# A change to a kernel

A Trainium2 kernel in raw Bass. Each change is traced through the code before it is run; then its result is given, and at the end why.

## The inputs

From the reference program:

~~~python
D_MODEL = 1024
BATCH = 1
SEQ = 512
DEPTH = 2
MEM_TOKENS = 256
GRID_W = 64
A_HEADS = 4
A_HEAD_DIM = D_MODEL // 8
A_WIDTH = A_HEADS * A_HEAD_DIM
A_CONV = 5
A_CHUNK = 128
B_HEADS = 8
B_HEAD_DIM = D_MODEL // 16
B_WIDTH = B_HEADS * B_HEAD_DIM
NA_ROWS = 8
NA_COLS = 16
C_HEADS = 8
C_HEAD_DIM = D_MODEL // 16
C_WIDTH = C_HEADS * 2 * C_HEAD_DIM
Q_BLOCK = 128
X_HEADS = 4
X_HEAD_DIM = D_MODEL // X_HEADS
FFN_HIDDEN = -(-8 * D_MODEL // (3 * 256)) * 256
ROPE_THETA = 10000.0
LN_EPS = 1e-5
DEEPNORM_ALPHA = (2 * DEPTH) ** 0.25
DEEPNORM_BETA = (8 * DEPTH) ** -0.25
N_EVEN = (DEPTH + 1) // 2
N_ODD = DEPTH // 2
EVEN_IN = 4 * A_WIDTH + 4 * A_HEADS + 3 * B_WIDTH
STATE_NEG = -1e30
HALF = D_MODEL // 2
HGRN_HEADS = 4
HGRN_DIM = HALF // HGRN_HEADS
HGRN_CHUNK = 64
FOX_HEADS = 8
FOX_DIM = HALF // FOX_HEADS
LRU_WIDTH = HALF
LRU_BLOCKS = 8
LRU_BLOCK_DIM = LRU_WIDTH // LRU_BLOCKS
LRU_C = 8.0
CONV_WIDTH = 4
SB_HEADS = 8
SB_DIM = HALF // SB_HEADS
EPS = 1e-5
def setup_inputs(seed=0):
    out = dict(first_inputs(seed))
    for name, value in second_inputs(seed + 1).items():
        if name != "x":
            out[name + "_2"] = value
    return out
def setup_inputs(seed=0):
    import zlib
    import numpy as np
    out = dict(_drawn_inputs(seed))
    spreads = {}
    factors = {'even_rpb': 25.489,
     'odd_lambda': 8.0,
     'odd_subln_g': 8.0,
     'ev_fox_bf_2': 64.0,
     'hgrn_lb_2': 5.585,
     'ev_hgrn_norm_g_2': 33.103,
     'od_conv_b_2': 3.782,
     'od_gate_a_b_2': 63.76,
     'od_gate_x_b_2': 22.004}
    for name, (base, spread) in spreads.items():
        noise = np.random.default_rng([zlib.crc32(name.encode()), seed]).standard_normal(out[name].shape)
        drawn = base * np.exp(spread * noise) if base else spread * noise
        out[name] = __import__('jax').numpy.asarray(drawn.astype(out[name].dtype))
    for name, factor in factors.items():
        out[name] = (out[name] * factor).astype(out[name].dtype)
    return out
~~~

## The kernel

This version passes the check below. Parts that the changes do not touch are left out, as marked.

~~~python
from contextlib import ExitStack
import numpy as np
import concourse.bass as bass
from concourse import mybir
F32 = mybir.dt.float32
F32R = mybir.dt.float32r
ALU = mybir.AluOpType
ACT = mybir.ActivationFunctionType
AX_X = mybir.AxisListType.X
P = 128
D = 1024
S = 512
NT = S // P
KD = D // P
# ... lines 15 to 18 left out
NEG = -1e30
# ... lines 20 to 32 left out
def build(nc, a, out, stages):
    with ExitStack() as ctx:
        sems = {}
        def sem(name):
            sems[name] = ctx.enter_context(nc.semaphore(name))
            return sems[name]
# ... lines 39 to 56 left out
        class Area:
            def __init__(self, region, off=0):
                self.region, self.off = region, off
            def __call__(self, name, shape, dt=F32):
                t = place(name, self.region, self.off, shape, dt)
                size = 4
                for n in shape[1:]:
                    size *= n
                self.off += (size + 31) // 32 * 32
                return t
        x_row = place("x_row", "x_row", 0, [P, NT, D])
        xT_hi = place("xT_hi", "X", 0, [P, KD, S], F32R)
        xT_lo = place("xT_lo", "X", 4 * KD * S, [P, KD, S], F32R)
# ... lines 70 to 82 left out
        rsum = small("rsum", [P, 64])
        rec = small("rec", [P, 64])
# ... lines 85 to 87 left out
        PS = ctx.enter_context(nc.psum_tensor("PS", [P, 8, 512], F32))
# ... lines 89 to 124 left out
        a_o = w("a_o", [P, NT, 512])
# ... lines 126 to 128 left out
        b_v = w("b_v", [P, NT, 512])
        a_row = w("a_row", [P, NT, D])
# ... lines 131 to 142 left out
        rows = a_row[:, :, 512:1024]
        w = Area("W", pre_at)
        rtab23 = w("rtab23", [P, 2, 16, 64])
        w = Area("W", pre_at)
        m_rb01 = w("m_rb01", [P, 2, 2, S])
        w = Area("W", 4 * (8 * S + NT * 4 * 129 + NT * 512 + 4 * S))
        m_rb23 = w("m_rb23", [P, 2, 2, S])
        w = Area("W", 4 * (8 * S + NT * 4 * 129))
        wg = w("wg", [P, 8, 100])
        w = Area("X")
# ... lines 153 to 155 left out
        m_qs2 = w("m_qs2", [P, S])
        mtmp = w("mtmp", [P, S])
        m_e = w("m_e", [P, S])
        m_qs = w("m_qs", [P, S])
# ... lines 160 to 168 stand in the diff
        d_kT = w("d_kT", [P, 8, S])
        d_v = w("d_v", [P, NT, D])
        d_row = w("d_row", [P, NT, D])
        d_cs = w("d_cs", [P, 2, S])
# ... lines 173 to 177 left out
        w = Area("W", 4 * (8 * S + 8 * S + NT * D + NT * D))
        d_sq = w("d_sq", [P, 2, 512])
        d_pt = w("d_pt", [P, 2, 512])
        w = Area("W")
# ... lines 182 to 236 left out
        panel_loaded = [sem(f"panel_loaded{i}") for i in range(NB)]
        panel_hi = sem("panel_hi")
        panel_hi_act = sem("panel_hi_act")
        panel_split = sem("panel_split")
        panel_lo_dve = sem("panel_lo_dve")
        panel_used = sem("panel_used")
        phase = {e: sem(f"phase_{e}") for e in ("pe", "act", "dve")}
        par_loaded = sem("par_loaded")
        x_loaded = [sem(f"x_loaded{t}") for t in range(NT)]
        proj_ready = sem("proj_ready")
        evac_act = sem("evac_act")
        evac_dve = sem("evac_dve")
# ... lines 249 to 256 stand in the diff
        std_ready = sem("std_ready")
        row_ready = sem("row_ready")
        turned = sem("turned")
        hi_ready = sem("hi_ready")
        lo_ready = sem("lo_ready")
        s_ready = sem("s_ready")
        stat_ready = sem("stat_ready")
        exp_done = sem("exp_done")
        p_ready = sem("p_ready")
        pt_psum = sem("pt_psum")
# ... lines 267 to 273 stand in the diff
            counts[name] = counts.get(name, 0) + n
            return counts[name]
        extra = {}
        def S_(name):
            if name not in extra:
                extra[name] = sem(name)
# ... lines 280 to 285 left out
        class Job:
            def __init__(self, kind, eng, name, i):
                self.kind, self.eng, self.name, self.i = kind, eng, name, i
                self.slots = 2 if kind in ("R", "GU") else 1
                self.panels = {"T": 1, "TM": 1, "X": 0}.get(kind, 2)
# ... lines 291 to 330 left out
        for st in stages:
# ... lines 332 to 394 left out
            def step(ins):
                n[0] += 1
                ins.then_inc(s, 1)
                eng.wait_ge(s, n[0])
# ... lines 399 to 412 left out
        def pe_projections(pe, jobs, after=None, extra_job=None, between=None):
# ... lines 414 to 456 left out
        def pe_split(pe, jobs, half, turns=None, bank_free=lambda i: None):
# ... lines 458 to 461 left out
            pe.wait_ge(lo_ready, n_turn["pe"])
# ... lines 463 to 481 left out
        n_turn = {"pe": 0, "act": 0, "dve": 0}
        n_direct = {"act": 0, "dve": 0}
        def pe_turn(pe, src, blocks, bank, wait_rows=None):
            n_turn["pe"] += 1
            if wait_rows is not None:
                pe.wait_ge(row_ready, wait_rows)
            for b in range(blocks):
                m = pe.transpose(PS[:, bank + b // 4, 128 * (b % 4):128 * (b % 4) + 128],
                                 src[:, 128 * b:128 * b + 128], ident)
            m.then_inc(turned, 1)
        def act_turn(act, dst_hi, k0, blocks, bank, t, gain=1.0):
            n_turn["act"] += 1
            act.wait_ge(turned, n_turn["act"] - n_direct["act"])
            for b in range(0, blocks, 4):
                m = act.activation(dst_hi[:, k0 + b:k0 + b + 4, 128 * t:128 * t + 128],
                                   PS[:, bank + b // 4, :].rearrange("p (k c) -> p k c", k=4), ACT.Copy, scale=gain)
            m.then_inc(hi_ready, 1)
        def dve_turn(dve, dst_hi, dst_lo, k0, blocks, bank, t, gain=None):
            n_turn["dve"] += 1
            dve.wait_ge(turned, n_turn["dve"] - n_direct["dve"])
            dve.wait_ge(hi_ready, n_turn["dve"])
            for b in range(0, blocks, 4):
                lo, hi = (dst[:, k0 + b:k0 + b + 4, 128 * t:128 * t + 128] for dst in (dst_lo, dst_hi))
                src = PS[:, bank + b // 4, :].rearrange("p (k c) -> p k c", k=4)
                if gain is None:
                    m = dve.tensor_tensor(lo, src, hi.bitcast(F32), ALU.subtract)
                else:
                    m = dve.scalar_tensor_tensor(out=lo, in0=src, scalar=gain, in1=hi.bitcast(F32),
                                                 op0=ALU.mult, op1=ALU.subtract)
            m.then_inc(lo_ready, 1)
        def act_direct(act, k0, bank, t, values_done):
            n_turn["act"] += 1
            n_direct["act"] += 1
            act.wait_ge(pv_done, values_done)
            act.activation(xT_hi[:, k0:k0 + 4, 128 * t:128 * t + 128],
                           PS[:, bank, :].rearrange("p (k c) -> p k c", k=4), ACT.Copy).then_inc(hi_ready, 1)
        def dve_direct(dve, k0, bank, t):
            n_turn["dve"] += 1
            n_direct["dve"] += 1
            dve.wait_ge(hi_ready, n_turn["dve"])
            lo, hi = (dst[:, k0:k0 + 4, 128 * t:128 * t + 128] for dst in (xT_lo, xT_hi))
            dve.tensor_tensor(lo, PS[:, bank, :].rearrange("p (k c) -> p k c", k=4), hi.bitcast(F32), ALU.subtract)\
                .then_inc(lo_ready, 1)
        cut_panels = [0, 1] + [n + k for i, n in enumerate(last_panel)
                               for k in ((0, 1, 2, 5, 6, 7, 8) if program[i + 1:] and program[i + 1][0][0] == "cross"
                                         else (0, 1, 2)) if n + k < len(panels)]
        dve_cuts = {0: (2, 3)}
        for i, n in enumerate(last_panel[:-1]):
            memory = program[i + 1][0][0] == "cross"
# ... lines 531 to 536 stand in the diff
            if n in cut_panels:
                dve.wait_ge(panel_hi_act, 2 * cut_panels.index(n) + 2)
            else:
                dve.wait_ge(panel_hi, 2 * (n + 1 - sum(k < n for k in cut_panels)))
            cs = slice(512 * quarters[0], 2048)
            dve.tensor_tensor(wlo[b][:, cs], raw[b][:, cs], whi[b][:, cs].bitcast(F32), ALU.subtract)\
                .then_inc(panel_lo_dve, 1)
        def act_cut(act, n):
# ... lines 545 to 547 left out
            for q in range(2):
                cs = slice(1024 * q, 1024 * q + 1024)
                act.activation(whi[b][:, cs], raw[b][:, cs], ACT.Copy).then_inc(panel_hi_act, 1)
# ... lines 551 to 636 left out
        def dve_block_out(dve, step, head, ln_loaded, x_copy=lambda dve, t: None):
# ... lines 638 to 678 left out
        def pe_rows(pe, row, blocks, stored):
            for t in range(NT):
                pe.wait_ge(o_out, stored(t))
                pe_turn(pe, row[:, t, :], blocks, 2 * t)
        def act_rows(act, k0, blocks):
            for t in range(NT):
                act_turn(act, xT_hi, k0, blocks, 2 * t, t)
        def dve_rows(dve, k0, blocks):
            for t in range(NT):
                dve_turn(dve, xT_hi, xT_lo, k0, blocks, 2 * t, t)
        def load_next(act):
            if at_stage[0] + 1 < len(code):
                code[at_stage[0] + 1]["act_load"](act)
        at_stage = [0]
        loads = {}
        def load(act, name, dst, src):
            s = name.rstrip("0123456789") + "_loaded"
            loads[name] = (S_(s), count(s, 16))
            act.dma_start(dst, src).then_inc(S_(s), 16)
        def evacuations(eng, me, jobs, f, after=lambda j: None):
# ... lines 699 to 702 left out
                    f(j).then_inc(done, 1)
                    after(j)
        class Units:
            lag = 3
# ... lines 707 to 712 stand in the diff
                self.group, self.s_free, self.p, self.pt, self.last_of = group, s_free, p, pt, last_of
                self.u0 = counts.get("units", 0)
                self.g0 = counts.get("groups", 0)
                self.groups = group(n - 1) + 1
                count("units", n)
                if not direct:
                    count("groups", self.groups)
            def ps(self, u):
                return self.s_banks[u % len(self.s_banks)]
            def ptb(self, u):
                return self.pt_banks[u % 2]
            def ob(self, u):
                return self.o_banks[self.group(u) % len(self.o_banks)]
        def pe_units(pe, A, scores, values, weights_ready, scored=0, free_banks=lambda u: None):
            nS = len(A.s_banks)
            opened = set()
            for i in range(A.n + A.lag + 1):
                for u in range(i, min(i + A.together, A.n) if i % A.together == 0 else i):
                    if u < scored:
                        continue
                    if u >= nS:
                        pe.wait_ge(A.s_free, A.u0 + u - nS + 1)
                    for m in scores(u, A.ps(u)):
                        m.then_inc(s_ready, 1)
                if A.lag <= i < A.n + A.lag:
# ... lines 738 to 740 left out
                    if u >= 2:
                        pe.wait_ge(pt_sb, A.u0 + u - 1)
                    for k in range(A.nk(u)):
                        m = pe.transpose(PS[:, A.ptb(u), 128 * k:128 * k + 128], A.p(u)[:, 128 * k:128 * k + 128], ident)
                    m.then_inc(pt_psum, 1)
                if i > A.lag:
                    u = i - A.lag - 1
                    pe.wait_ge(pt_sb, A.u0 + u + 1)
                    g = A.group(u)
                    if g not in opened:
                        opened.add(g)
                        if g >= len(A.o_banks):
                            if A.direct:
                                pe.wait_ge(lo_ready, n_turn["pe"] + g - len(A.o_banks) + 1)
                            else:
                                pe.wait_ge(o_out, A.g0 + g - len(A.o_banks) + 1)
                    if A.direct:
                        if u % 2 == 0:
                            continue
                        for k in range(A.nk(u)):
                            for v in (u - 1, u):
# ... lines 762 to 764 left out
                                if k == A.nk(v) - 1:
                                    m.then_inc(pv_done, 1)
# ... lines 767 to 772 left out
                    m.then_inc(pv_done, 1)
        def act_units(act, A, exps, more=lambda u: None, begun=0):
            for i in range(A.n + A.lag):
                if i >= A.lag:
                    u = i - A.lag
                    act.wait_ge(pt_psum, A.u0 + u + 1)
                    if u >= A.pts:
                        act.wait_ge(pv_done, A.u0 + u - A.pts + 1)
                    w = 128 * A.nk(u)
                    act.activation(A.pt(u)[:, 0:w], PS[:, A.ptb(u), 0:w], ACT.Copy).then_inc(pt_sb, 1)
                    more(u)
                if begun <= i < A.n:
                    exps(i)
        def dve_units(dve, A, stats_, store, prepare=None):
            todo, to_prepare = [], []
            behind = A.behind
            for i in range(A.n + behind + 1):
                if i < A.n:
                    stats_(i)
                    if A.last_of(i):
                        todo.append((i, A.group(i)))
                        to_prepare.append((i, A.group(i)))
                while prepare and to_prepare and (to_prepare[0][0] + behind - 1 <= i or i >= A.n):
                    u, g = to_prepare.pop(0)
                    dve.wait_ge(pv_done, A.u0 + u + 1)
                    prepare(g)
                while todo and (todo[0][0] + behind <= i or i >= A.n):
                    u, g = todo.pop(0)
                    dve.wait_ge(pv_done, A.u0 + u + 1)
                    m = store(g, A.ob(u))
                    if not A.direct:
# ... lines 804 to 811 stand in the diff
        def stage_cross(st, jobs):
            l = st[1]
            mem = a["mem"]
            A = Units(NT * 4, lambda u: MT, [0, 1, 2, 3], [4, 5], [6, 7], lambda u: u // 2, exp_done,
                      lambda u: c_p[:, u % 3, :], lambda u: c_pt[:, u % 2, :], lambda u: u % 2 == 1)
            def act_load(act):
# ... lines 818 to 820 left out
            def memory_pe(pe):
                pe.wait_ge(*loads[f"mem{l}"])
                first = n_turn["pe"] - NT
                for t in range(MT):
                    pe.wait_ge(lo_ready, first + t + 1)
                    pe_turn(pe, mem_row[:, t, :], KD, 2 * t)
# ... lines 827 to 832 left out
            def head_pe(pe, turns):
                pe.wait_ge(lo_ready, n_turn["pe"])
# ... lines 835 to 871 left out
            def dve(dve, step):
# ... lines 873 to 875 left out
                def stat(u):
                    dve.wait_ge(s_ready, A.u0 + u + 1)
                    dve.tensor_reduce(nmx[:, u:u + 1], PS[:, A.ps(u), 0:MEM], AX_X, ALU.max, negate=True)\
                        .then_inc(stat_ready, 1)
# ... lines 880 to 887 left out
            def pe(pe):
                pe_projections(pe, late)
                pe.wait_ge(lo_ready, n_turn["pe"])
                pe_projections(pe, q_jobs)
                def scores(u, bank):
                    t, h = u // 4, u % 4
                    if t == 0:
                        pe.wait_ge(evac_act, q_jobs[h].done[1])
                    for k in range(2):
                        m = pe.matmul(PS[:, bank, 0:MEM], c_qT[:, 2 * h + k, 128 * t:128 * t + 128], c_kT[:, 2 * h + k, :],
                                      start=k == 0, stop=k == 1, skip_group_check=True)
                    return [m]
                def values(u, k):
# ... lines 901 to 907 left out
        UNITS = NF // 2 - 1
# ... lines 909 to 911 left out
        def stage_ffn(st, jobs):
            f = stage_no["ffn"]
            stage_no["ffn"] += 1
            g0 = UNITS * f
# ... lines 916 to 961 left out
            def act(act, step):
                def hi(q):
                    u, k = divmod(q, 7)
                    g = g0 + u
                    if k in (0, 3, 5):
                        act.wait_ge(*loaded(u, {0: 0, 3: 2, 5: 3}[k]))
                    else:
                        act.wait_ge(t_done, 4 * g + {1: 1, 2: 2, 6: 3, 4: 4}[k])
                    if q >= 4:
                        act.wait_ge(u_prod, 7 * g0 + q - 3)
                    act.activation(ring_hi[q % 4][1][:, :, :], source(u, k)[0][:, :, :], ACT.Copy).then_inc(b_hi, 1)
                def sum_to_hi(i):
                    act.wait_ge(sums, 4 * f + (1, 2, 3, 4)[i])
                    src = (sum_lo[0][0][:, :, :], sum_lo[1][0][:, :, :], x32[:, k_high, low], sum_lo[2][0][:, :, :])[i]
                    dst = (sum_hi[0][1][:, :, :], sum_hi[1][1][:, :, :], xT_hi[:, k_low, high], sum_hi[2][1][:, :, :])[i]
                    act.activation(dst, src, ACT.Copy).then_inc(sums_hi, 1)
# ... lines 978 to 1026 left out
            def dve(dve, step):
                def lo(q):
# ... lines 1029 to 1031 left out
                    src, dst = source(u, k)
                    dve.tensor_tensor(dst[:, :, :], src[:, :, :], ring_hi[q % 4][1][:, :, :].bitcast(F32), ALU.subtract)\
                        .then_inc(b_lo, 1)
                def weight_sum(u, j):
# ... lines 1036 to 1049 left out
                    dve.tensor_tensor(out, p, q, ALU.subtract).then_inc(t_done, 1)
# ... lines 1051 to 1061 left out
                def sum_to_lo(i):
                    dve.wait_ge(sums_hi, 4 * f + (1, 2, 4, 3)[i])
                    if i < 3:
                        src, dst, hi = sum_lo[i][0][:, :, :], sum_lo[i][1][:, :, :], sum_hi[i][1][:, :, :]
                    else:
                        src, dst, hi = x32[:, k_high, low], xT_lo[:, k_low, high], xT_hi[:, k_low, high]
                    dve.tensor_tensor(dst, src, hi.bitcast(F32), ALU.subtract).then_inc(sums_lo, 1)
                def hidden_lo(i):
                    dve.wait_ge(split_hi, NF // 2 * f + i + 1)
                    dve.tensor_tensor(hs_lo[i % 4][:, :, :], h_all[:, 2 * i:2 * i + 2, :], hs_hi[i % 4][:, :, :].bitcast(F32),
                                      ALU.subtract).then_inc(split_lo, 1)
                assert turns_before[index] == n_turn["dve"], (turns_before[index], n_turn["dve"])
                dve.wait_ge(lo_ready, n_turn["dve"])
# ... lines 1075 to 1081 left out
                dve.tensor_tensor(s2, s1, x32[:, k_low, low], ALU.subtract).then_inc(sums, 1)
                dve.wait_ge(sums, 4 * f + 2)
                s4 = x32[:, k_high, low]
                dve.tensor_tensor(s4, s4, s2, ALU.subtract).then_inc(sums, 1)
# ... lines 1086 to 1102 left out
                for u in range(UNITS):
                    g = g0 + u
                    a_, c_, b_ = banks(u)
                    for k in range(7):
# ... lines 1107 to 1127 left out
                        if u == 0 and k == 1:
                            weight_sum(0, 3)
                            dve.tensor_tensor(sum_lo[2][0][:, :, :], x32[:, k_low, low], x32[:, k_low, high], ALU.subtract)                                .then_inc(sums, 1)
# ... lines 1131 to 1150 left out
            def pe(pe):
# ... lines 1152 to 1159 left out
                for u in range(UNITS):
# ... lines 1161 to 1164 left out
                    for k in range(7):
                        q = 7 * u + k
                        bank = (a_, c_, b_, a_, b_, c_, b_)[k]
# ... lines 1168 to 1181 left out
                        pe.wait_ge(b_lo, 7 * g0 + q + 1)
                        h_, l_ = ring_hi[q % 4][1], source(u, k)[1]
                        xh, xl = moving[k]
                        for c in range(2):
                            cs = slice(128 * c, 128 * c + 128)
                            for kk in range(4):
                                m = product(pe, PS[:, bank, 256 * c:256 * c + 256], (h_[:, kk, cs], l_[:, kk, cs]),
# ... lines 1189 to 1192 left out
                return hs_hi[k // 2 % 4][:, k % 2, ts], hs_lo[k // 2 % 4][:, k % 2, ts]
            return {"act_load": lambda act: None, "act": act, "dve": dve, "pe": pe, "head": head,
                    "lhs": (lhs_of, NF, lambda i: (split_lo, NF // 2 * f + i + 1)),
                    "free": [(3, evac_unit, 5 * last), (2, evac_unit, 5 * last),
# ... lines 1197 to 1212 stand in the diff
                load(act, "gates", wg[:, :, :], a["gates_w"].rearrange("(k p) c -> p k c", p=P))
                load(act, "gates", winmask[:, :], a["winmask"])
            e_of = lambda j: m_e if j % 2 == 0 else m_e2
            qs_of = lambda j: m_qs if j % 2 == 0 else m_qs2
# ... lines 1217 to 1228 left out
            def act(act, step):
# ... lines 1230 to 1240 left out
                def evac(j):
                    s = j.slot[0]
                    if j.name in ("q", "k"):
                        for c in range(2):
# ... lines 1245 to 1247 left out
                            if i == 0:
                                act.wait_ge(G["ones_ready"], 1)
# ... lines 1250 to 1269 left out
                def row_exponentials(j):
# ... lines 1271 to 1284 left out
                    act.activation(mcol[:, :, :, :, :].rearrange("p a b c d -> p (a b c d)"), PS[:, 2 * cols.slot[0], 0:96],
                                   ACT.Copy).then_inc(evac_gates, 1)
# ... lines 1287 to 1294 left out
                def keys(j):
# ... lines 1296 to 1299 left out
                    for c in range(NT):
                        m = act.activation(m_kp[:, chunk(c)], PS[:, kq_bank(h) + 1, chunk(c)], ACT.Copy,
                                           scale=mcol[:, 2, d, c, h:h + 1])
                    m.then_inc(G["m_kps"], 1)
                def divide(j):
                    h, d = j // 2, j % 2
                    act.wait_ge(G["m_den"], j + 1)
                    if d == 1 and j >= 3:
                        act.wait_ge(G["m_sum"], h)
                    for c in range(NT):
                        dst = a_row[:, c, 128 * h:128 * h + 128] if d == 0 else m_out[:, chunk(c)]
                        m = act.activation(dst, PS[:, num_bank(j) + c // 2, 129 * (c % 2):129 * (c % 2) + 128], ACT.Copy,
                                           scale=m_rec(j)[:, c:c + 1])
                    m.then_inc(G["m_out"], 1)
                keys(0)
                for j in range(8):
                    h, d = j // 2, j % 2
                    act.wait_ge(G["m_arg"], j + 1)
                    if j >= 2:
                        act.wait_ge(G["m_num"], j - 1)
                    for c in range(NT):
                        m = act.activation(e_of(j)[:, chunk(c)], mtmp[:, chunk(c)], ACT.Exp, bias=mcol[:, 0, d, c, h:h + 1])
                    m.then_inc(G["m_exp"], 1)
# ... lines 1323 to 1326 left out
                    if j == 2:
                        act.wait_ge(G["m_st"], 1)
                        broadcast_rows(act, 7)
                    if j == 5:
                        act.wait_ge(G["m_st"], 4)
# ... lines 1332 to 1334 left out
                act.wait_ge(G["m_st"], 8)
                load_table(act, 2)
                def exps(u):
                    if u == 2:
                        divide(7)
                    if u in (8, 16):
                        act.wait_ge(stat_ready, A.u0 + u)
# ... lines 1342 to 1350 stand in the diff
                dve.memset(a_pre[:, :, S + 2:S + 4], 0.0).then_inc(G["ones_ready"], 1)
                dve.wait_ge(*loads["gates"])
                wide = wg[:, :, :].rearrange("p k c -> p (k c)")
                dve.memset(wg_hi[:, 800:828].bitcast(F32), 0.0)
                dve.memset(wg_lo[:, 800:828].bitcast(F32), 0.0)
                step(dve.tensor_copy(wg_hi[:, 0:800], wide))
                dve.tensor_tensor(wg_lo[:, 0:800], wide, wg_hi[:, 0:800].bitcast(F32), ALU.subtract)\
# ... lines 1358 to 1364 left out
                step(dve.tensor_tensor(f, g_min, g_abs[0:4, :, :], ALU.subtract))
# ... lines 1366 to 1423 left out
                def denominators(j):
                    h, d = j // 2, j % 2
                    dve.wait_ge(G["m_num"], j + 1)
                    if j >= 2:
                        dve.wait_ge(G["m_out"], j - 1)
                    num = PS[:, num_bank(j):num_bank(j) + 2, 0:258].rearrange("p b (c e) -> p b c e", c=2)
                    col = lambda ap: ap.rearrange("p (b c) -> p b c", b=2).unsqueeze(3)
# ... lines 1431 to 1434 left out
                    dve.reciprocal(m_rec(j), scol[:, 0:4]).then_inc(G["m_den"], 1)
                def outputs(h):
                    dst = a_row[:, :, 128 * h:128 * h + 128]
                    dve.wait_ge(G["m_out"], 2 * h + 2)
# ... lines 1439 to 1445 stand in the diff
                    if j >= 1:
                        dve.wait_ge(G["m_exp"], j)
                    mask = pcol("ge" if d == 0 else "le")
                    dve.tensor_tensor(mtmp[:, :].rearrange("p (c l) -> p c l", c=NT),
                                      mask.unsqueeze(1).to_broadcast([P, NT, 128]),
                                      rb(j)[:, 0, :].rearrange("p (c l) -> p c l", c=NT), ALU.subtract).then_inc(G["m_arg"], 1)
                    dve.tensor_tensor(qs_of(j)[:, :], a_qk[:, h, :], rb(j)[:, 1, :], ALU.mult).then_inc(G["m_qsi"], 1)
# ... lines 1453 to 1467 left out
                    m.then_inc(G["m_st"], 1)
                    dve.wait_ge(G["m_exp"], j + 1)
                    dve.tensor_tensor(e_of(j)[:, :], e_of(j)[:, :], PS[:, kq_bank(h), :], ALU.mult).then_inc(G["m_sm"], 1)
                    if j >= 1:
                        denominators(j - 1)
# ... lines 1473 to 1478 stand in the diff
                        denominators(7)
                    if u == 4:
                        outputs(3)
                    if t == 0 and u >= 2:
                        window(h)
                    dve.wait_ge(s_ready, A.u0 + u + 1)
                    if u >= 2:
                        dve.wait_ge(exp_done, A.u0 + u - 1)
                    dve.tensor_tensor_reduce(out=n_add[:, u % 2, :], in0=PS[:, A.ps(u), :],
# ... lines 1488 to 1503 stand in the diff
                    bank = 2 * j.slot[0]
                    if j is gates:
                        pe.wait_ge(G["wg_cut"], 1)
                        for k in range(KD):
                            ws = slice(100 * k, 100 * k + 128)
                            m = product(pe, PS[:, bank, :], (wg_hi[:, ws], wg_lo[:, ws]), (xT_hi[:, k, :], xT_lo[:, k, :]),
# ... lines 1510 to 1512 left out
                    for kind, src in enumerate((g_rows[0:4, 0:2, :], g_rows[0:4, 2:4, :], g_abs[0:4, :, :])):
                        for d in range(2):
                            for c in range(NT):
                                o = 4 * ((kind * 2 + d) * NT + c)
                                m = pe.transpose(PS[:, bank, o:o + 4], src[:, d, chunk(c)], ident[0:4, 0:4])
# ... lines 1518 to 1521 left out
                def prepare(j):
                    h, d = j // 2, j % 2
                    if d == 0:
                        if j >= 4:
                            pe.wait_ge(G["m_sm"], j - 2)
                            pe.wait_ge(G["m_kps"], j - 2)
                            pe.wait_ge(G["m_out"], j - 2)
# ... lines 1529 to 1534 left out
                    if j >= 1:
                        pe.wait_ge(G["m_st"], j)
                    pe.wait_ge(G["m_kps"], j + 1)
                    for c in orders[d][0:3]:
                        m = pe.matmul(PS[:, 4 + c // 2, 129 * (c % 2):129 * (c % 2) + 129], m_kp[:, chunk(c)],
                                      a_v[:, c, h, :], start=True, stop=True, skip_group_check=True)
# ... lines 1541 to 1546 stand in the diff
                prepare(0)
                for j in range(8):
                    h, d = j // 2, j % 2
                    if j < 7:
                        prepare(j + 1)
                    else:
                        pe.wait_ge(G["m_out"], 6)
                        for u in range(2):
                            scores(u).then_inc(s_ready, 1)
                    pe.wait_ge(G["m_sm"], j + 1)
                    if j >= 2:
                        pe.wait_ge(G["m_out"], j - 1)
# ... lines 1559 to 1563 left out
                                          skip_group_check=True)
                    m.then_inc(G["m_num"], 1)
                def free_banks(u):
                    if u == 0:
# ... lines 1568 to 1578 stand in the diff
            A.behind = 7
            chunk = lambda c: slice(128 * c, 128 * c + 128)
            swapped, swap_read = S_("rope_swapped"), S_("rope_swap_read")
            rope_jobs = [j for j in jobs if j.name in "qk"]
# ... lines 1583 to 1585 left out
            rms_cols = lambda g: [rec[:, o:o + 4] for o in (8 * (g % 2), 8 * (g % 2) + 4)]
            def act_load(act):
                load(act, "rope", d_cs[:, :, :], a["rope"])
            def act(act, step):
                act.wait_ge(lam_in, 1)
                act.activation(scol[:, 18:20], scol[:, 16:18], ACT.Exp).then_inc(lam_exp, 1)
                for j in rope_jobs:
                    act.wait_ge(proj_ready, j.ready)
                    for c in range(2):
# ... lines 1595 to 1597 left out
                        for p in range(0, P, 32):
                            m = act.activation(d_sw[p ^ 32:(p ^ 32) + 32, n % 2, :], PS[p:p + 32, 2 * j.slot[0] + c, :], ACT.Copy,
                                               scale=0.125 if j.name == "q" else 1.0)
# ... lines 1601 to 1606 left out
                def exps(u):
                    act.wait_ge(stat_ready, A.u0 + u + 1)
# ... lines 1609 to 1614 left out
                    m.then_inc(exp_done, 1)
                def squares(u):
# ... lines 1617 to 1619 left out
                    act.wait_ge(pv_done, A.u0 + 4 * g + 4)
                    if g >= 2:
                        act.wait_ge(sq_in, g - 1)
                    act.activation(d_sq[:, g % 2, :], PS[:, A.ob(4 * g), :], ACT.Square).then_inc(sq_done, 1)
# ... lines 1624 to 1631 left out
            def dve(dve, step):
# ... lines 1633 to 1641 left out
                def evac(j):
                    for c in range(2):
                        n = j.i + c + (8 if j.name == "k" else 0)
                        dst = (d_qT if j.name == "q" else d_kT)[:, j.i + c, :]
# ... lines 1646 to 1656 left out
                def combine(u):
                    dve.wait_ge(exp_done, A.u0 + u + 1)
# ... lines 1659 to 1662 left out
                    if u >= 3:
                        dve.wait_ge(pt_psum, A.u0 + u - 2)
                    dve.scalar_tensor_tensor(out=d_a[:, u % 3, :], in0=d_p[:, u % 3, 1, :], scalar=ratio,
                                             in1=d_p[:, u % 3, 0, :], op0=ALU.mult, op1=ALU.add).then_inc(p_ready, 1)
                def stat(u):
                    dve.wait_ge(s_ready, A.u0 + u + 1)
                    n = 2 * (u % 32)
                    dve.tensor_reduce(nmx[:, n:n + 2], PS[:, 2 * (u % 2):2 * (u % 2) + 2, :], AX_X, ALU.max, negate=True)\
                        .then_inc(stat_ready, 1)
# ... lines 1672 to 1694 left out
            def pool(pool):
                for g in range(8):
                    pool.wait_ge(rms_in, g + 1)
                    ms, rstd_ = rms_cols(g)
                    pool.tensor_tensor(rstd_, ms, rec[:, 16:20], ALU.pow).then_inc(rms_root, 1)
            def pe(pe):
                pe_split(pe, jobs, 1)
                def scores(u, bank):
                    t, h = u // 8, u % 8
                    for c in range(2):
                        half = slice(64 * c, 64 * c + 64)
                        m = pe.matmul(PS[:, bank + c, :], d_qT[half, h, chunk(t)], d_kT[half, h, :],
                                      start=True, stop=True, skip_group_check=True)
                    return [m]
                def values(u, k):
# ... lines 1710 to 1717 left out
                def free_banks(u):
# ... lines 1719 to 1724 left out
        def stage_hgrn(st, jobs):
# ... lines 1726 to 1769 left out
            def act_load(act):
# ... lines 1771 to 1868 left out
            def dve(dve, step):
# ... lines 1870 to 1900 left out
                def evac(j):
# ... lines 1902 to 1905 left out
                    dst = g_v if j.name == "v" else f_v
# ... lines 1907 to 1999 left out
                def stat(u):
# ... lines 2001 to 2005 left out
                    dve.tensor_tensor_reduce(out=f_add[:, u % 2, 0:n], in0=PS[:, A.ps(u), 0:n], in1=f_c(h)[:, 0:n],
                                             scale=-1.0, scalar=-NEG, op0=ALU.add, op1=ALU.min,
# ... lines 2008 to 2016 left out
            def pool(pool):
                pool.wait_ge(proj_ready, jobs[-1].ready)
                for n, (h, l) in enumerate(turn_d):
                    if n >= 2:
                        pool.wait_ge(G["g_exp"], at_ex[turn_d[n - 2]] + 1)
                    differences(pool, h, l, g_d2[:, n % 2, :])
                pool.wait_ge(G["gs_in"], 1)
                pool.tensor_tensor(scol[:, 0:16], scol[:, 16:32], rec[:, 32:48], ALU.pow).then_inc(G["g_rms"], 1)
                pool.wait_ge(G["g_rms"], 1)
                n = 0
                for t in range(NT):
                    v = g_row[:, t, 0:512].rearrange("p (h d) -> p h d", h=4)
                    for factor in (scol[:, 4 * t:4 * t + 4].unsqueeze(2).to_broadcast([P, 4, 128]),
                                   pcol("norm_g").unsqueeze(1).to_broadcast([P, 4, 128]),
                                   g_g[:, t, :].rearrange("p (h d) -> p h d", h=4)):
                        pool.tensor_tensor(v, v, factor, ALU.mult).then_inc(G["g_norm"], 1)
                        n += 1
                        pool.wait_ge(G["g_norm"], n)
            def pe(pe):
# ... lines 2036 to 2107 left out
                def scores(u, bank):
                    t, h = u // 8, u % 8
                    half = slice(64 * (h % 2), 64 * (h % 2) + 64)
                    m = pe.matmul(PS[:, bank, 0:128 * (t + 1)], f_qT[half, h // 2, chunk(t)], f_kT[half, h // 2, 0:128 * (t + 1)],
                                  start=True, stop=False, skip_group_check=True)
                    if h % 2 == 0:
                        return []
                    other = A.ps(u - 1)
                    return [pe.matmul(PS[:, b, chunk(t)], ident, pcol("le"), start=False, stop=True, skip_group_check=True)
                            for b in (other, bank)]
                def values(u, k):
# ... lines 2119 to 2124 left out
        def stage_lru(st, jobs):
# ... lines 2126 to 2133 left out
            def act_load(act):
                load(act, "lru_w", l_w[:, :, :, :], a["lru_gates"])
            def act(act, step):
# ... lines 2137 to 2180 left out
                def exps(u):
                    n = 128 * A.nk(u)
                    act.wait_ge(s_ready, A.u0 + u + 1)
# ... lines 2184 to 2186 left out
                    act.activation(s_neg[:, u % 4, 0:n], PS[:, A.ps(u), 0:n], ACT.Sigmoid, scale=-1.0)\
                        .then_inc(exp_done, 1)
                def hi(u):
                    if u % 8 == 1 and u > 8:
                        act_direct(act, 4, A.ob(u - 2), A.group(u - 2), A.u0 + u - 1)
                act_units(act, A, exps, hi)
                act_direct(act, 4, A.ob(A.n - 1), NT - 1, A.u0 + A.n)
            def dve(dve, step):
# ... lines 2195 to 2231 left out
                def stat(u):
                    n = 128 * A.nk(u)
                    c = s_c[:, u % 2, :]
                    dve.wait_ge(exp_done, A.u0 + u + 1)
                    dve.tensor_tensor_scan(c[:, S - n:S][:, ::-1], s_neg[:, u % 4, 0:n][:, ::-1],
                                           s_zero[:, 0:n], 1.0, ALU.mult, ALU.max).then_inc(stat_ready, 1)
                    dve.wait_ge(stat_ready, A.u0 + u + 1)
                    if u >= 3:
                        dve.wait_ge(pt_psum, A.u0 + u - 2)
# ... lines 2241 to 2245 left out
            def pool(pool):
                pool.wait_ge(stat_ready, A.u0 + 1)
                for i in range(4):
                    pool.tensor_scalar(xT_hi[:, i, :], l_r[:, i, :], 1.0, 1.0, ALU.mult, ALU.mult).then_inc(G["lru_cut"], 1)
                    pool.wait_ge(G["lru_cut"], 2 * i + 1)
                    pool.tensor_tensor(xT_lo[:, i, :], l_r[:, i, :], xT_hi[:, i, :].bitcast(F32), ALU.subtract)\
                        .then_inc(G["lru_cut"], 1)
            def pe(pe):
# ... lines 2254 to 2268 left out
                def scores(u, bank):
                    t, h = u // 8, u % 8
                    half = slice(64 * (h % 2), 64 * (h % 2) + 64)
                    pe.matmul(PS[:, bank, 0:128 * (t + 1)], s_qT[half, h // 2, chunk(t)], s_kT[half, h // 2, 0:128 * (t + 1)],
                              start=True, stop=False, skip_group_check=True)
                    if h % 2 == 0:
                        return []
                    other = A.ps(u - 1)
                    return [pe.matmul(PS[:, b, chunk(t)], ident, pcol("lt"), start=False, stop=True, skip_group_check=True)
                            for b in (other, bank)]
                def values(u, k):
                    h = u % 8
                    return s_v[:, k, 64 * h:64 * h + 64], slice(64 * (h % 2), 64 * (h % 2) + 64), 128 * (h // 2)
                pe_units(pe, A, scores, values, lambda u: (G["sb_weights"], u + 1))
                n_turn["pe"] += NT
                pe.wait_ge(G["lru_cut"], 8)
            return {"act_load": act_load, "act": act, "dve": dve, "pe": pe, "pool": pool}
        turns_before = []
# ... lines 2287 to 2293 stand in the diff
                  "lru": stage_lru}
        code = []
        for n, (st, jobs) in enumerate(program):
            c = makers[st[0]](st, jobs)
            c["kind"] = st[0]
            c["ln"] = st[-1]
            c.setdefault("head", {"pe": lambda pe, turns, jobs=jobs: pe_split(pe, jobs, 0, turns),
                                  "act": lambda act, turns: turns(), "dve": lambda dve, turns: turns()})
            c.setdefault("lhs", (lambda k, ts: (xT_hi[:, k, ts], xT_lo[:, k, ts]), KD, None))
# ... lines 2303 to 2503 left out
~~~

## The check

Each version is built for the chip and then run in the instruction-level simulator with its race detector on. The run must end, and the outputs must be finite and agree with the reference within bounds. A version can fail by a data race, a semaphore race, a deadlock, NaN or inf, wrong values, a read of memory that it has not written, or a refusal by the build. The simulator fills memory that was never written with NaN and refuses most reads of bytes that still belong to an earlier tile. The race detector takes semaphore waits and drains, with what follows from them, as order. Queue order serves between TensorE's matmuls and transposes, except in the row-tile case below; on another engine it does not order a compute instruction's write after an earlier compute instruction's read, whatever the distance. It also counts as data races, when nothing orders them, two engines on one PSUM bank and 32-partition quadrant, reads included; two matmuls from different row tiles of one tiling mode into one bank and quadrant; and two Pool instructions in which different Q7 cores both read or both write the same 16 partitions, the cores being counted from each operand's start partition. A wait on an engine's compute instruction covers its earlier compute instructions. Most reads of SBUF or PSUM bytes last written under another tensor's name are refused, padding included.

## Change 1, to the kernel above

~~~diff
--- before.py
+++ after.py
@@ -160,9 +160,9 @@
         m_out = w("m_out", [P, S])
         m_kp = w("m_kp", [P, S])
         m_rb456 = w("m_rb456", [P, 3, 2, S])
-        w = Area("X", 2 * 4 * KD * S - 4 * 7 * 512)
+        w = Area("W")
+        n_p = w("n_p", [P, 6, 512])
         n_add = w("n_add", [P, 2, 512])
-        n_p = w("n_p", [P, 3, 512])
         n_pt = w("n_pt", [P, 2, 512])
         w = Area("W")
         d_qT = w("d_qT", [P, 8, S])
@@ -249,8 +249,6 @@
         evac_gates = sem("evac_gates")
         act_step = sem("act_step")
         dve_step = sem("dve_step")
-        act_out = sem("act_out")
-        dve_out = sem("dve_out")
         y_ready = sem("y_ready")
         mean_ready = sem("mean_ready")
         var_ready = sem("var_ready")
@@ -267,7 +265,6 @@
         pt_sb = sem("pt_sb")
         pv_done = sem("pv_done")
         o_out = sem("o_out")
-        pe_step = sem("pe_step")
         stored = sem("stored")
         counts = {}
         def count(name, n=1):
@@ -531,6 +528,16 @@
             for k in ((1, 2, 3, 4, 5, 6, 7, 8) if memory else (1, 2)):
                 dve_cuts[n + k] = (1, 2, 3)
         cut_order = sorted(dve_cuts)
+        def act_block(act, k, bank, values_done):
+            n_turn["act"] += 1
+            n_direct["act"] += 1
+            act.wait_ge(pv_done, values_done)
+            act.activation(xT_hi[:, k, :], PS[:, bank, :], ACT.Copy).then_inc(hi_ready, 1)
+        def dve_block(dve, k, bank):
+            n_turn["dve"] += 1
+            n_direct["dve"] += 1
+            dve.wait_ge(hi_ready, n_turn["dve"])
+            dve.tensor_tensor(xT_lo[:, k, :], PS[:, bank, :], xT_hi[:, k, :].bitcast(F32), ALU.subtract).then_inc(lo_ready, 1)
         def dve_cut(dve, n):
             b = n % NB
             quarters = dve_cuts[n]
@@ -707,6 +714,7 @@
             behind = 4
             together = 1
             pts = 2
+            ps_ = 3
             def __init__(self, n, nk, s_banks, pt_banks, o_banks, group, s_free, p, pt, last_of, direct=False):
                 self.direct = direct
                 self.n, self.nk, self.s_banks, self.pt_banks, self.o_banks = n, nk, s_banks, pt_banks, o_banks
@@ -804,8 +812,8 @@
                         m.then_inc(o_out, 1)
         def softmax_exp(act, A, u, src, scale, width, p):
             act.wait_ge(stat_ready, A.u0 + u + 1)
-            if u >= 3:
-                act.wait_ge(pt_psum, A.u0 + u - 2)
+            if u >= A.ps_:
+                act.wait_ge(pt_psum, A.u0 + u - A.ps_ + 1)
             act.activation(p[:, 0:width], src, ACT.Exp, bias=nmx[:, u:u + 1], scale=scale,
                            accum_out=rsum[:, u:u + 1]).then_inc(exp_done, 1)
         stage_no = {"cross": 0, "ffn": 0}
@@ -1197,16 +1205,16 @@
                              (0, evac_unit, 5 * last + 4), (1, evac_unit, 5 * last + 5)]}
         def stage_even(st, jobs):
             head_of, tile_of = lambda u: 2 * (u // 8) + u % 2, lambda u: u // 2 % NT
-            A = Units(8 * NT, lambda u: 4, [0, 1], [2, 3], [4, 5, 6, 7], tile_of, stat_ready,
-                      lambda u: n_p[:, u % 3, :], lambda u: n_pt[:, u % 2, :], lambda u: u >= 6 * NT and u % 2 == 1)
-            A.groups = NT
-            A.together = 2
+            A = Units(8 * NT, lambda u: 4, [0, 1, 4, 5], [2, 3], [6, 7], lambda u: u // 8, stat_ready,
+                      lambda u: n_p[:, u % 6, :], lambda u: n_pt[:, u % 2, :], lambda u: u % 8 == 7, direct=True)
+            A.together, A.lag, A.ps_, A.behind = 2, 4, 6, 7
             rtab = lambda h: (rtab01 if h % 4 < 2 else rtab23)[:, h % 2, :, :]
             gates, cols = (j for j in jobs if j.kind == "X")
             conv_jobs = [j for j in jobs if j.name in ("q", "k")]
             names = ["gate_abs", "gate_ln", "wg_cut", "pre_ready", "conv_ready", "k_silu",
                      "row_exp_in", "row_exps", "rows_out", "m_kq", "m_kv",
-                     "m_num", "m_arg", "m_qsi", "m_st", "m_sm", "m_kps", "m_exp", "m_den", "m_out", "m_sum", "ones_ready"]
+                     "m_num", "m_arg", "m_qsi", "m_st", "m_sm", "m_kps", "m_exp", "m_den", "m_out", "m_sum", "m_rows", "ones_ready",
+                     "n_rec", "n_even", "n_odd"]
             G = {n: S_(n) for n in names}
             chunk = lambda c: slice(128 * c, 128 * c + 128)
             def act_load(act):
@@ -1342,9 +1350,14 @@
                         load_table(act, u // 4 + 2)
                         load_table(act, u // 4 + 3)
                     softmax_exp(act, A, u, n_add[:, u % 2, :], -1.0, 512, A.p(u))
-                act_units(act, A, exps)
+                def hi(u):
+                    if u % 8 == 1 and u > 8:
+                        act_block(act, 4 + A.group(u - 2), A.ob(u - 2), A.u0 + u - 1)
+                act_units(act, A, exps, hi)
+                act_block(act, 7, A.ob(A.n - 1), A.u0 + A.n)
                 load_next(act)
-                act_rows(act, 0, KD)
+                for t in range(NT):
+                    act_turn(act, xT_hi, 0, 4, A.s_banks[t], t)
             def dve(dve, step):
                 dve.memset(a_v[:, :, :, 128:129], 1.0)
                 dve.memset(a_pre[:, :, 0:2], 0.0)
@@ -1439,7 +1452,7 @@
                     m = dve.tensor_tensor(dst, dst, m_out[:, :].rearrange("p (t e) -> p t e", t=NT), ALU.add)
                     m.then_inc(G["m_sum"], 1)
                     dve.wait_ge(G["m_sum"], h + 1)
-                    step(dve.tensor_tensor(dst, dst, a_o[:, :, 128 * h:128 * h + 128], ALU.mult))
+                    dve.tensor_tensor(dst, dst, a_o[:, :, 128 * h:128 * h + 128], ALU.mult).then_inc(G["m_rows"], 1)
                 for j in range(8):
                     h, d = j // 2, j % 2
                     dve.wait_ge(S_(f"rows_in{j % 7}"), 16 * (j // 7 + 1))
@@ -1473,6 +1486,11 @@
                 def window(h):
                     dve.wait_ge(S_(f"rtab_loaded{h % 4}"), 16 * (h // 4 + 1))
                     step(dve.tensor_tensor(rtab(h), rtab(h), winmask[:, :].unsqueeze(1).to_broadcast([P, 16, 64]), ALU.add))
+                def scale(u):
+                    dve.wait_ge(exp_done, A.u0 + u + 2)
+                    dve.reciprocal(rec[:, u:u + 2], rsum[:, u:u + 2]).then_inc(G["n_rec"], 1)
+                    dve.wait_ge(G["n_rec"], u // 2 + 1)
+                    dve.tensor_scalar(A.p(u), A.p(u), rec[:, u:u + 1], None, ALU.mult).then_inc(G["n_even"], 1)
                 def stat(u):
                     h, t = head_of(u), tile_of(u)
                     if u == 2:
@@ -1488,16 +1506,21 @@
                                              in1=rtab(h)[:, 7 - 2 * t:15 - 2 * t, :].rearrange("p a b -> p (a b)"),
                                              scale=-1.0, scalar=-NEG, op0=ALU.add, op1=ALU.min,
                                              accum_out=nmx[:, u:u + 1]).then_inc(stat_ready, 1)
+                    if u % 2 == 1 and u >= 3:
+                        scale(u - 3)
+                    if u == A.n - 1:
+                        scale(u - 1)
                 def store(g, bank):
-                    step(dve.reciprocal(rec[:, 8 * g:8 * g + 8].rearrange("p (a b) -> p a b", a=4),
-                                        rsum[:, 0:32].rearrange("p (a t b) -> p a t b", a=4, t=NT)[:, :, g, :]))
-                    return dve.tensor_tensor(a_row[:, g, 512:1024].rearrange("p (h d) -> p h d", h=8),
-                                             PS[:, bank, :].rearrange("p (h d) -> p h d", h=8),
-                                             rec[:, 8 * g:8 * g + 8].unsqueeze(2).to_broadcast([P, 8, 64]), ALU.mult)
+                    dve_block(dve, 4 + g, bank)
                 window(0)
                 window(1)
                 dve_units(dve, A, stat, store)
-                dve_rows(dve, 0, KD)
+                for t in range(NT):
+                    dve_turn(dve, xT_hi, xT_lo, 0, 4, A.s_banks[t], t)
+            def pool(pool):
+                for u in range(1, A.n, 2):
+                    pool.wait_ge(G["n_rec"], u // 2 + 1)
+                    pool.tensor_scalar(A.p(u), A.p(u), rec[:, u:u + 1], None, ALU.mult).then_inc(G["n_odd"], 1)
             def pe(pe):
                 pe_split(pe, jobs, 1)
                 def extra_job(j):
@@ -1541,6 +1564,8 @@
                     m.then_inc(G["m_kv"], 1)
                 def scores(u):
                     h, t = head_of(u), tile_of(u)
+                    if u == 2:
+                        pe.wait_ge(G["m_st"], 8)
                     half = slice(64 * (h % 2), 64 * (h % 2) + 64)
                     return pe.matmul(PS[:, A.ps(u), :], b_qT[half, h // 2, chunk(t)], b_kT[half, h // 2, :],
                                      start=True, stop=True, skip_group_check=True)
@@ -1568,11 +1593,15 @@
                         pe.wait_ge(G["m_st"], 8)
                         pe.wait_ge(G["m_out"], 8)
                 def values(u, k):
-                    h = head_of(u)
-                    return b_v[:, k, 64 * h:64 * h + 64], 64 * h, 64
-                pe_units(pe, A, lambda u, bank: [scores(u)], values, lambda u: (exp_done, A.u0 + u + 1), 2, free_banks)
-                pe_rows(pe, a_row, KD, lambda t: A.g0 + t + 1)
-            return {"act_load": act_load, "act": act, "dve": dve, "pe": pe}
+                    h, t = head_of(u), tile_of(u)
+                    return b_v[:, k, 64 * h:64 * h + 64], slice(64 * (h % 2), 64 * (h % 2) + 64), 128 * t
+                pe_units(pe, A, lambda u, bank: [scores(u)], values,
+                         lambda u: (G["n_odd" if u % 2 else "n_even"], u // 2 + 1), 2, free_banks)
+                n_turn["pe"] += NT
+                pe.wait_ge(G["m_rows"], 4)
+                for t in range(NT):
+                    pe_turn(pe, a_row[:, t, 0:512], 4, A.s_banks[t])
+            return {"act_load": act_load, "act": act, "dve": dve, "pe": pe, "pool": pool}
         def stage_odd(st, jobs):
             A = Units(8 * NT, lambda u: 4, [0, 2], [4, 5], [6, 7], lambda u: u // 4, exp_done,
                       lambda u: d_a[:, u % 3, :], lambda u: d_pt[:, u % 2, :], lambda u: u % 4 == 3)
@@ -2287,7 +2316,7 @@
         turned_tiles = NT
         for n, (st, jobs) in enumerate(program):
             turns_before.append(turned_tiles)
-            turned_tiles += 0 if st[0] == "ffn" else NT
+            turned_tiles += 0 if st[0] == "ffn" else 2 * NT if st[0] == "even" else NT
             if n + 1 < len(program):
                 turned_tiles += NT + (MT if program[n + 1][0][0] == "cross" else 0)
         makers = {"even": stage_even, "cross": stage_cross, "ffn": stage_ffn, "odd": stage_odd, "hgrn": stage_hgrn,
~~~

### Trace

1. The hunks, in order.
- n_p grows to 6 slots; n_p, n_add and n_pt move from the tail of X to the start of W.
- act_out, dve_out and pe_step are deleted.
- act_block and dve_block are added: xT_hi/xT_lo row k, all 512 columns, hi_ready and lo_ready.
- Units.ps_ = 3 is added, and softmax_exp waits by A.ps_.
- stage_even: score banks 0,1,4,5; transpose banks 2,3; output banks 6,7; group u//8; direct; lag 4, ps_ 6, behind 7; semaphores m_rows, n_rec, n_even, n_odd.
- act: act_block calls, then four-block turns from s_banks.
- dve: m_rows replaces a step; scale(u) on rec; store becomes dve_block.
- pool scales odd units.
- pe: scores(2) waits m_st 8; values become transposed; m_rows wait; four-block turns.
- turned_tiles counts 2*NT for even.

2. Memory at the start of W. n_p takes 6*2048 = 12288 bytes, n_add 4096 (to 16384), n_pt 4096 (to 20480). The offset `4 * (8 * S + NT * 4 * 129)` used for wg suggests 16384 bytes of a_qk followed by 8256 of a_v. Is a_qk still read when n_add is written? scores(0) and scores(1) are issued on PE after prepare(7), and stat(0) waits s_ready, which covers PE's earlier reads. DVE's own reads of a_qk for `qs_of(j)` come before that write and touch the q rows, while n_add lies over rows 6 and 7. ACT's exp waits stat_ready, which covers DVE. n_pt lies over a_v, read by num(7); pt(0) waits pt_psum, issued after num(7). Closed by those waits.

3. Score pipeline. scores(2) uses bank 4, where `PS[:, 4 + c // 2, ...]` held the state products; m_st ≥ 8 closes that. At i=4, scores 4 and 5 wait stat_ready ≥ 1 and 2, then T0 needs n_even ≥ 1. scale(0) is issued in stat(3) and needs exp_done ≥ 2; exps 0 and 1 need nothing from T0. In the middle, T14 needs scale(14), issued in stat(17), which needs s_ready 18 (PE i=16) and exp_done 16; ACT's exps(15) follows pt(11), and T11 is earlier on PE. At the end, stat(31) issues scale(28) and scale(30); exp_done 32 needs pt(27), whose T27 needs n_rec 14 from stat(29). No cycle.

4. p slots. exps(6) rewrites slot 0 after `u - A.ps_ + 1` = 1 on pt_psum, and T0 had waited n_even. Slot 1 likewise passes through Pool's n_odd. Pool works on SBUF only, starts at partition 0 and reads rec after n_rec. rsum[:, u:u+2] is complete at exp_done u+2. Closed.

5. Could scale overwrite a live m_rec column? The definition of m_rec is left out, so a clash cannot be shown. divide(7) is in exps(2), ahead of exp 2's increment; scale(4), in stat(7), comes behind exp_done 6. scale(0) and scale(2) touch columns 0 to 3. Nothing printed makes that a fault.

6. Value products. With pts 2, pt(2) waits pv_done ≥ 1, given after v=0's last k. PE at i=6 waits pt_sb 2 and issues units 0 and 1; at i=7 it waits pt_sb 3, which only needs pv_done 1. Heads of a pair write partitions 0–63 and 64–127, different quadrants. No stall.

7. Output blocks. act_block for group 0 runs in hi(9), waiting pv_done 8, and reads bank 6. dve_block runs at i=14 after hi_ready and increments lo_ready. PE reopens bank 6 for group 2 at unit 16, waiting lo_ready n+1. Groups 1 and 2 follow in hi(17) and hi(25), group 3 after the loop. xT rows 4 to 7 lie over m_ tensors in X: outputs(3) ran at u=4 and the pv_done chain passes DVE's later n_even. Closed.

8. Counts. PE adds 4 for blocks and 4 for turns; ACT and DVE add the same, with n_direct 4, so turned is awaited at the right values. turned_tiles gives 8. m_rows reaches 4 once per head. PE's first turn into bank 0 comes after n_even 16, hence after stat(31), so the score banks are free.

9. Who uses the turn banks next? Formerly turn t of this stage held banks 2t and 2t+1. Now turns 0,1,2,3 hold banks 0,1,4,5. The next stage's memory code says `first = n_turn["pe"] - NT`, then `pe.wait_ge(lo_ready, first + t + 1)` and `pe_turn(pe, mem_row[:, t, :], KD, 2 * t)`. This one is not in the diff. With KD = 8, `bank + b // 4` makes memory turn 0 write banks 0 and 1.

10. Are the previous NT turns the even stage's? In stage_cross, head_pe starts by waiting lo_ready up to n_turn, takes `turns` as an argument, and late memory jobs precede the q projections; that fits memory turns placed before the normalised rows are turned. The lo_ready waits, rather than evacuation waits, fit banks last held by the even stage's turns. The call site is left out.

11. Under that order, memory turn 0 waits for first+1, which is dve_turn 0 only: bank 0 is free. Bank 1 holds even turn 1, read by act_turn(…, A.s_banks[1], 1) and then dve_turn, finishing at first+2. Does another wait help? `loads["mem..."]` is a DMA started by load_next before the turns, and lo_ready first+1 comes before DVE's read of bank 1. Neither covers it. PE's transposes into bank 1 are unordered with ACT and DVE reads of the same bank and quadrants. The Trainium skill's PSUM page calls such sharing a collision that hardware does not arbitrate. Memory turn 1 writes banks 2 and 3, free by then.

12. Weighing. The unit pipeline, p slots and counts hold together. The bank move breaks the pairing of turn t with banks 2t, 2t+1 that the unedited memory turns assume, and bank 1 is then written under a wait that covers bank 0 only. The uncertainty is the unseen call site: an earlier wait there for every lo_ready would close it. The forecast is a data race on PSUM bank 1.

Verdict before the run: it fails with a data race (chance of passing: 36 in 100).

### Result

The version failed with a data race.

~~~text
PsumBankConflict: PSUM bank conflict (core 0): PE WRITE(PS) and the earlier Activation READ(PS) both use PSUM bank 1, partitions 0-31, and nothing orders them: the earlier instruction is Activation instruction #251 and engine PE is only synchronized with Activation instructions through #250.
Prior Instruction I-2666 : ACT Activation wait:S[turned]>=6 out=[dt.float32r@xT_hi_50_set+128:[[4096, 128], [512, 4], [1, 128]]] in=[dt.float32@PS_set+512:[[4096, 128], [1, 512]], 0, 1, 0] func=ActivationFunctionType.Copy  update:S[hi_ready]++1
Current Instruction I-12223 :  PE Matmult out=[dt.float32@PS_set+512:[[4096, 128], [1, 128]]] in=[dt.float32@par_62_set:[[983, 128], [1, 128]], dt.float32@mem_row_143_set+512:[[2048, 128], [1, 128]]] start_tensor_calc=True stop_tensor_calc=True is_transpose=True tile_size=(128, 128) tile_position=(0, 0) 
~~~

## Trying a fix

Step 11 found it: the PE write is a `mem_row` transpose into bank 1; Activation #251, `turned` >= 6, is even turn 1's read, while PE knows only #250. Pairing turns with banks 2t again needs a wait, because blocks hold banks 6 and 7.

~~~diff
--- before.py
+++ after.py
@@ -1358,5 +1358,5 @@
                 load_next(act)
                 for t in range(NT):
-                    act_turn(act, xT_hi, 0, 4, A.s_banks[t], t)
+                    act_turn(act, xT_hi, 0, 4, 2 * t, t)
             def dve(dve, step):
                 dve.memset(a_v[:, :, :, 128:129], 1.0)
@@ -1517,5 +1517,5 @@
                 dve_units(dve, A, stat, store)
                 for t in range(NT):
-                    dve_turn(dve, xT_hi, xT_lo, 0, 4, A.s_banks[t], t)
+                    dve_turn(dve, xT_hi, xT_lo, 0, 4, 2 * t, t)
             def pool(pool):
                 for u in range(1, A.n, 2):
@@ -1600,6 +1600,7 @@
                 n_turn["pe"] += NT
                 pe.wait_ge(G["m_rows"], 4)
+                pe.wait_ge(lo_ready, n_turn["pe"])
                 for t in range(NT):
-                    pe_turn(pe, a_row[:, t, 0:512], 4, A.s_banks[t])
+                    pe_turn(pe, a_row[:, t, 0:512], 4, 2 * t)
             return {"act_load": act_load, "act": act, "dve": dve, "pe": pe, "pool": pool}
         def stage_odd(st, jobs):
~~~

Turns now use banks 0, 2, 4 and 6, so the memory wait for turn t frees both banks it writes. Banks 0 and 4 are free after `n_even` 16, bank 2 after `pt_sb` 32, and bank 6 after the new `lo_ready` wait. No output block depends on these turns, so no cycle arises. The remaining risk is a second fault in left-out code, such as memory overlaid by the moved buffers. Chance of passing: 77 in 100.

The patched version passed the check.

The patched version passed, though it was not run on a chip. The move back to banks 2t cures the race. The note before the run was wrong that this move needs a wait: turn 3 writes only bank 6 of the two output banks, and DVE issues block 2, the last read there, at i = 30, before `scale(30)` in `stat(31)`. PE's wait for `n_even` 16 before it transposes unit 30 therefore covers that read already, and the block had itself waited for ACT's read. The added `lo_ready` wait orders more than needed: it also holds turn 0 for block 3, which read bank 7, a bank that no turn of this stage writes. The lines of `pe_units` that wait on the weights are left out, so this rests on the `n_even` count passed to it. No run tested the added wait alone.

## Why change 1 failed

The deciding rule, from the check and the Trainium skill's PSUM page, is that two engines on one bank and quadrant need an order. Before the change, turn t held banks 2t and 2t+1, the pair that memory turn t writes, so `pe.wait_ge(lo_ready, first + t + 1)` covered both. The page says hardware does not arbitrate, so overlap on a chip could return wrong reads and raise `PSUM_COLLISION`; the failing version was not run there.

The trace in hindsight. The trace's forecast was right. Step 9 decided it by setting banks 0, 1, 4, 5 beside the memory turns' `2 * t`; step 11 followed it to bank 1. The message confirms the ACT half of that pair; the four direct blocks are not counted in `turned`. Step 10 rested on a call site that is left out, and the result settles that doubt. Step 5 stayed open on the unprinted `m_rec`; the patched version keeps the same `rec` writes and passed.

To carry over. When a stage's last PSUM tiles move to other banks, recheck the next stage's first writers: a count wait on turn t covers only the banks that turn t and earlier work used, not the bank of turn t + 1, so an eight-block turn over two banks needs both covered.
